# A change to a kernel

A Trainium2 kernel in raw Bass. Each change is traced through the code before it is run; then its result is given, and at the end why.

## The inputs

From the reference program:

~~~python
D_MODEL = 1024
BATCH = 1
SEQ = 256
DEPTH = 2
DEC_BATCH = 8
DEC_SEQ = 4
PAST_LEN = 1024
PAGE_SIZE = 128
N_EVEN = (DEPTH + 1) // 2
N_ODD = DEPTH // 2
D_FF = 2816
EPS = 1e-6
H_A = 8
DH_A = 64
H_IDX = 16
D_IDX = 64
TOPK_MAX = 256
IDX_Q_BLOCK = 64
H_B = 8
DH_B = 64
R_DECAY = 64
R_AAA = 64
R_GATE = 128
D_B_IN = 3 * H_B * DH_B + R_DECAY + R_AAA + R_GATE
LNX_EPS = 64e-5
H_C = 4
DK_C = 64
DV_C = 128
ROPE_BASE = 10000.0
H_D = 4
DK_D = 64
DV_D = 128
CONV_W = 4
CHUNK = 64
D_AB_IN = 3 * H_A * DH_A + H_IDX * D_IDX + D_IDX + H_IDX + D_B_IN
D_AB_OUT = H_A * DH_A + H_B * DH_B
D_CD_IN = 2 * H_C * DK_C + 2 * H_C * DV_C + 2 * H_D * DK_D + 2 * H_D * DV_D + 2 * H_D
D_CD_OUT = H_C * DV_C + H_D * DV_D
kernel_name = 'hybrid_dsa_rwkv7_retnet_mlstm_step'
F32 = jnp.float32
~~~

The reference program's inputs, by name, type and shape:

~~~text
x_prompt: float32 [1, 256, 1024]
x_sample: float32 [8, 4, 1024]
cache_k: float32 [1, 80, 128, 8, 64]
cache_v: float32 [1, 80, 128, 8, 64]
cache_kidx: float32 [1, 80, 128, 64]
state_rwkv: float32 [1, 8, 8, 64, 64]
state_shift: float32 [1, 8, 1792]
state_ret: float32 [1, 8, 4, 64, 128]
state_mlstm_C: float32 [1, 8, 4, 128, 64]
state_mlstm_n: float32 [1, 8, 4, 64]
state_mlstm_m: float32 [1, 8, 4]
state_conv: float32 [1, 8, 3, 512]
page_table: int32 [8, 8]
norm_g: float32 [2, 6, 1024]
ffn_wg: float32 [2, 2, 1024, 2816]
ffn_wu: float32 [2, 2, 1024, 2816]
ffn_wd: float32 [2, 2, 2816, 1024]
ab_w_in: float32 [1, 1024, 4432]
ab_w_out: float32 [1, 1024, 1024]
kidx_g: float32 [1, 64]
rwkv_mu: float32 [1, 1792]
rwkv_w0: float32 [1, 512]
rwkv_w2: float32 [1, 64, 512]
rwkv_a0: float32 [1, 512]
rwkv_a2: float32 [1, 64, 512]
rwkv_g2: float32 [1, 128, 512]
rwkv_kk: float32 [1, 512]
rwkv_ka: float32 [1, 512]
rwkv_rk: float32 [1, 8, 64]
rwkv_lnx_g: float32 [1, 512]
rwkv_lnx_b: float32 [1, 512]
cd_w_in: float32 [1, 1024, 3080]
cd_w_out: float32 [1, 1024, 1024]
ret_gn: float32 [1, 4, 128]
conv_w: float32 [1, 4, 512]
conv_b: float32 [1, 512]
mlstm_if_b: float32 [1, 2, 4]
mlstm_gn: float32 [1, 4, 128]
~~~

## The kernel

This version passes the check below. Parts that the changes do not touch are left out, as marked.

~~~python
from collections import namedtuple
from contextlib import ExitStack
import numpy as np
import concourse.bass as bass
from concourse import mybir
F32 = mybir.dt.float32
I32 = mybir.dt.int32
ALU = mybir.AluOpType
ACT = mybir.ActivationFunctionType
AX_X = mybir.AxisListType.X
P = 128
D_MODEL, D_FF = 1024, 2816
KT = D_MODEL // P
# ... lines 14 to 17 left out
NT = TP + NS
EPS = 1e-6
RING = 4
# ... lines 21 to 23 left out
AHEAD = 3
F32R = mybir.dt.float32r
class Chip:
    def __init__(self, nc, ctx, ins, outs):
        self.nc, self.ctx, self.ins, self.outs = nc, ctx, ins, outs
        self.n_pool = ins["cache_i"].shape[0]
        self.pairs = 0
        self.pairs_sent = 0
        self.downs = 0
        self.downs_sent = 0
        self.presplit = 0
        self.stage_sems = []
        self.stores = 0
        sb, sem = self.sb, self.sem
# ... lines 38 to 44 left out
        self.rstd = sb("rstd", [P, NT])
        self.gains = sb("gains", [P, 12, KT])
        self.ident = sb("ident", [P, P])
        self.ones = sb("ones", [P, P])
        self.half_ones = sb("half_ones", [P, P])
        self.eps = sb("eps", [P, 4])
        self.ring, self.ring_lo = self.two_types("ring", [P, RING, 2, KT, P])
        self.whi = nc.alloc_sbuf_tensor_at("pair_hi", [P, RING, 2, KT, P], F32R, offset=(nc.sbuf_top - size) // 32 * 32)
        self.down, self.down_lo = self.two_types("down", [P, DSLOTS, DK, P])
        self.ring_landed = [sem(f"ring_landed{i}") for i in range(RING)]
        self.down_landed = [sem(f"down_landed{i}") for i in range(DSLOTS)]
        self.pair_masked, self.pair_split = sem("pair_masked"), sem("pair_split")
# ... lines 57 to 62 stand in the diff
        self.tails = 0
        self.post_sum, self.post_sd, self.x_new, self.x_sq, self.pre_sum, self.pre_sd = (
            sem(n) for n in ("post_sum", "post_sd", "x_new", "x_sq", "pre_sum", "pre_sd"))
        self.post_inverse, self.post_spread = sem("post_inverse"), sem("post_spread")
        self.y_done, self.y_squared, self.ysq_added = (sem(n) for n in ("y_done", "y_squared", "ysq_added"))
        self.gate_scaled, self.up_scaled, self.silu_done, self.hidden_done = (
            sem(n) for n in ("gate_scaled", "up_scaled", "silu_done", "hidden_done"))
        self.chain = {e: sem(f"chain_{e}") for e in ("dve", "act", "pool")}
        self.links = {e: 0 for e in ("dve", "act", "pool")}
        psum = ctx.enter_context(nc.psum_tensor("psum", [P, 8, BANK], F32))
        self.banks = [psum[:, i] for i in range(8)]
        self.two_banks = [psum[:, 2 * b:2 * b + 2] for b in range(3)]
# ... lines 75 to 90 left out
    def stage_sem(self, name):
        self.stage_sems.append(self.nc.alloc_semaphore(name=name))
        return self.stage_sems[-1]
# ... lines 94 to 97 left out
    def sem(self, name):
        return self.ctx.enter_context(self.nc.semaphore(name))
    def link(self, engine, which, ins):
        self.links[which] += 1
        ins.then_inc(self.chain[which], 1)
        engine.wait_ge(self.chain[which], self.links[which])
# ... lines 104 to 108 left out
def send_pairs(c, sp, stream, first, n):
    for j in range(first, first + n):
        s = c.pairs_sent % RING
        if c.pairs_sent >= RING:
            sp.wait_ge(c.pair_done, c.pairs_sent - RING + 1)
        sp.dma_start(c.ring[:, s].rearrange("p a k m -> p (a k m)"), stream[j]).then_inc(c.ring_landed[s], 16)
        c.pairs_sent += 1
def send_pair_loop(c, sp, stream, first, rounds):
    sent0 = c.pairs_sent
    with sp.Fori(0, rounds) as i:
        for u in range(RING):
            s = (sent0 + u) % RING
            sp.wait_ge(c.pair_done, i * RING + (sent0 + u - RING + 1))
            sp.dma_start(c.ring[:, s].rearrange("p a k m -> p (a k m)"),
                         stream[bass.ds(i * RING + (first + u), 1)].rearrange("a p n -> (a p) n")
                         ).then_inc(c.ring_landed[s], 16)
    c.pairs_sent += rounds * RING
def send_downs(c, sp, stream, first, n):
    for j in range(first, first + n):
# ... lines 128 to 130 left out
        sp.dma_start(c.down[:, s].rearrange("p k m -> p (k m)"), stream[j]).then_inc(c.down_landed[s], 16)
# ... lines 132 to 134 left out
def act_mask(act, hi, a):
    return act.activation(hi, a, ACT.Copy)
def low_bits(eng, lo, a, hi):
    return eng.tensor_tensor(lo, a, hi.bitcast(F32), ALU.subtract)
def three_products(pe, out, w_hi, w_lo, x_hi, x_lo, start, stop):
    pe.matmul(out, w_hi, x_hi, start=start, stop=False)
    pe.matmul(out, w_hi, x_lo, start=False, stop=False)
    return pe.matmul(out, w_lo, x_hi, start=False, stop=stop)
def split_pair(c, dve, first, u, i=0):
    s = (first + u) % RING
    hi, w, lo = (a[:, s].rearrange("p a k m -> p (a k m)") for a in (c.whi, c.ring, c.ring_lo))
    dve.wait_ge(c.ring_landed[s], 16 * (i + (first + u) // RING + 1))
# ... lines 147 to 152 stand in the diff
    c.presplit = n
def first_round(i):
    return isinstance(i, int) and i == 0
def bank_pair(u, i=0):
    return 2 if first_round(i) and u == 1 else 1 if first_round(i) and u == 0 else u % 2
def pair_products(c, pe, out, first, u, half, k):
    s = (first + u) % RING
    return three_products(pe, out[:, 0:NT], c.whi[:, s, half, k], c.ring_lo[:, s, half, k], c.xhi[:, k], c.xlo[:, k], k == 0, k == KT - 1)
def first_two_pairs(c, pe, first, pre, side_by_side):
    def products_of_high(u, half, k):
        s = (first + u) % RING
        out = c.banks[2 + 2 * u + half][:, 0:NT]
        pe.matmul(out, c.whi[:, s, half, k], c.xhi[:, k], start=(k == 0), stop=False)
        pe.matmul(out, c.ring_lo[:, s, half, k], c.xhi[:, k], start=False, stop=False)
    def product_of_low(u, half, k):
        s = (first + u) % RING
        return pe.matmul(c.banks[2 + 2 * u + half][:, 0:NT], c.whi[:, s, half, k], c.xlo[:, k], start=False, stop=(k == KT - 1))
# ... lines 170 to 176 stand in the diff
        pe.wait_ge(c.xlo_made, KT * pre + k + 1)
        for u in us:
            for half in range(2):
                mm = product_of_low(u, half, k)
            if k == KT - 1:
                mm.then_inc(c.pair_done, 1)
    if side_by_side:
        for k in range(KT):
            tiles((0, 1), k)
    else:
        for u in range(2):
            for k in range(KT):
                tiles((u,), k)
class Pre:
    def __init__(self, c, name, gain, ctx, scratch=None):
        self.c, self.gain, self.nth = c, gain, c.pres
        c.pres += 1
        self.sq = scratch or c.sb(f"sq_{name}", [P, KT, NT], ctx=ctx)
        self.sqsum = c.sb(f"sqsum_{name}", [P, NT], ctx=ctx)
        self.sd = c.sb(f"sd2_{name}", [P, NT], ctx=ctx)
    def act_high(self, act, n):
        c = self.c
        act.activation(c.xhi[:, n], c.x[:, n], ACT.Copy, scale=c.gains[:, self.gain, n:n + 1]).then_inc(c.xhi_made, 1)
    def act_square(self, act, n0, n1):
        act.activation(self.sq[:, n0:n1], self.c.x[:, n0:n1], ACT.Square).then_inc(self.c.x_sq, n1 - n0)
    def act_sd(self, act, bank):
        c = self.c
        act.wait_ge(c.pre_sum, self.nth + 1)
        act.activation(self.sd[:, :], bank[:, 0:NT], ACT.Sqrt, scale=1.0 / D_MODEL,
                       bias=c.eps[:, 0:1]).then_inc(c.pre_sd, 1)
    def dve_low(self, dve, n):
        c = self.c
        dve.wait_ge(c.xhi_made, KT * self.nth + n + 1)
        dve.scalar_tensor_tensor(c.xlo[:, n], c.x[:, n], c.gains[:, self.gain, n:n + 1], c.xhi[:, n].bitcast(F32),
                                 ALU.mult, ALU.subtract).then_inc(c.xlo_made, 1)
    def dve_rstd(self, dve):
# ... lines 213 to 223 stand in the diff
        pool.tensor_tensor(self.sq[:, 0:2], self.sq[:, 0:2], self.sq[:, 2:4], ALU.add).then_inc(c.sq_added, 1)
        pool.wait_ge(c.sq_added, 3 * self.nth + 2)
        pool.tensor_tensor(self.sqsum[:, :], self.sq[:, 0], self.sq[:, 1], ALU.add).then_inc(c.sq_added, 1)
    def pe(self, pe, bank):
        c = self.c
        pe.wait_ge(c.sq_added, 3 * (self.nth + 1))
        pe.matmul(bank[:, 0:NT], c.ones[:, :], self.sqsum[:, :], start=True, stop=True).then_inc(c.pre_sum, 1)
QT = NT // 4
TILES = ((0, 1), (1, 2), (2, 4), (4, 6), (6, 8))
class Tail:
    def __init__(self, c, name, yg, ysq, y2_last, factor, next_gain, ctx, scratch=None):
        self.c, self.yg, self.ysq, self.y2_last, self.factor = c, yg, ysq, y2_last, factor
        self.sd = c.sb(f"sd_{name}", [P, QT], ctx=ctx)
        self.rpost = c.sb(f"rpost_{name}", [P, QT], ctx=ctx)
        self.t = scratch[0] if scratch else c.sb(f"t_{name}", [P, KT, NT], ctx=ctx)
        self.pre = Pre(c, name, next_gain, ctx, scratch[1] if scratch else None) if next_gain is not None else None
        self.done = c.tails
        c.tails += 1
    def pe(self, pe, ysq_added, y_squared, base, bank):
        c = self.c
        pe.wait_ge(ysq_added, (KT - 1) * (self.done + 1))
        for q in range(4):
            pe.matmul(bank[32 * q:32 * q + 32, 0:QT], c.ones[:, 0:32], self.ysq[:, q * QT:q * QT + QT], start=True, stop=False)
        pe.wait_ge(y_squared, base + KT)
        for q in range(4):
            mm = pe.matmul(bank[32 * q:32 * q + 32, 0:QT], c.ones[:, 0:32], self.y2_last[:, q * QT:q * QT + QT], start=False, stop=True)
        mm.then_inc(c.post_sum, 1)
    def pe_between(self, pe, w, a):
        c = self.c
        if self.pre is not None:
            for _ in range(8):
                pe.matmul(c.banks[7][:, 0:NT], w, a, start=True, stop=True)
        pe.wait_ge(c.post_inverse, self.done + 1)
        for q in range(4):
            mm = pe.matmul(c.banks[1][:, q * QT:q * QT + QT], c.ident[:, 32 * q:32 * q + 1].to_broadcast([P, P]), self.rpost[:, :], start=True, stop=True)
        mm.then_inc(c.post_spread, 1)
        if self.pre is not None:
            for _ in range(12):
                pe.matmul(c.banks[7][:, 0:NT], w, a, start=True, stop=True)
    def warm(self, act):
        act.activation(self.sd[:, 0:1], self.c.eps[:, 0:1], ACT.Sqrt)
    def act(self, act, bank):
# ... lines 266 to 268 left out
        act.activation(self.sd[:, :], bank[:, 0:QT], ACT.Sqrt, scale=f2 / D_MODEL,
                       bias=c.eps[:, 0:1] if f2 == 1 else c.eps[:, 1:2]).then_inc(c.post_sd, 1)
        if self.pre is None:
            return
        for n0, n1 in TILES:
            act.wait_ge(c.x_new, KT * self.done + n1)
            for n in range(n0, n1):
                self.pre.act_high(act, n)
            self.pre.act_square(act, n0, n1)
    def dve(self, dve):
        c = self.c
        dve.wait_ge(c.post_sd, self.done + 1)
        dve.reciprocal(self.rpost[:, :], self.sd[:, :]).then_inc(c.post_inverse, 1)
        dve.wait_ge(c.post_spread, self.done + 1)
        def lows(n0, n1):
            if self.pre is not None:
                for n in range(n0, n1):
                    self.pre.dve_low(dve, n)
        def scaled(n0, n1):
            r = c.banks[1][:, 0:NT].rearrange("p (a t) -> p a t", a=1).to_broadcast([P, n1 - n0, NT])
            c.links["dve"] += 1
            dve.tensor_tensor(self.t[:, n0:n1], self.yg[:, n0:n1], r, ALU.mult).then_inc(c.chain["dve"], 1)
        def added(n0, n1):
            dve.wait_ge(c.chain["dve"], c.links["dve"])
            dve.tensor_tensor(c.x[:, n0:n1], c.x[:, n0:n1], self.t[:, n0:n1], ALU.add).then_inc(c.x_new, n1 - n0)
# ... lines 294 to 311 left out
class Stage:
    def __init__(self, sync, tensor, scalar, vector, gpsimd=None):
        self.sync, self.tensor, self.scalar, self.vector, self.gpsimd = sync, tensor, scalar, vector, gpsimd
def together(nc, *stages):
    with nc.Block() as block:
        @block.sync
        def _(sp):
# ... lines 319 to 321 left out
        def _(pe):
            for s in stages:
                s.tensor(pe)
        @block.scalar
        def _(act):
            for s in stages:
                s.scalar(act)
        @block.vector
        def _(dve):
            for s in stages:
                s.vector(dve)
        @block.gpsimd
        def _(pool):
            for s in stages:
# ... lines 336 to 373 stand in the diff
    gain = 6 * (f // 2) + (1 if f % 2 == 0 else 5)
    gu, dn = c.ins["w_gu"][f], c.ins["w_down"][f]
    gate_scaled, up_scaled, silu_done, hidden_done = c.gate_scaled, c.up_scaled, c.silu_done, c.hidden_done
    y_done, y_squared, ysq_added = c.y_done, c.y_squared, c.ysq_added
    pairs0, y0, y1 = FT * f, KT * c.tails, (KT - 1) * c.tails
    first, first_down = c.pairs, c.downs
    rounds, rest = (FT - RING) // RING, (FT - RING) % RING
    loops = (FT - AHEAD) // RING
    with ExitStack() as ctx:
        def sb(n, shape, dt=F32):
            return c.sb(f"{n}{f}", shape, dt, ctx=ctx)
        hfree, hhi = c.two_types(f"hidden_hi{f}", [P, FT, NT], ctx)
# ... lines 386 to 393 left out
    def sync(sp):
        send_pair_loop(c, sp, gu, RING, rounds)
        send_pairs(c, sp, gu, RING + rounds * RING, rest)
# ... lines 397 to 401 left out
        if next_gain is None:
            for g in range(KT // 2):
                sp.wait_ge(c.x_new, KT * tail.done + 2 * g + 2)
                c.store(sp, c.outs["y"][:, 2 * g:2 * g + 2], c.x[:, 2 * g:2 * g + 2])
            stores_done(c, sp)
    def tensor(pe):
        def up_pair(u, i=0):
            pe.wait_ge(c.pair_split, i * RING + (first + u + 1))
            if first_round(i) and u == 3:
                pe.wait_ge(up_scaled, pairs0 + 1)
            elif u > 3 or not first_round(i):
                pe.wait_ge(up_scaled, i * RING + (pairs0 + u - 1))
# ... lines 414 to 423 stand in the diff
            for u in range(RING):
                up_pair(u, i)
        for u in range(FT - FT % RING, FT):
            up_pair(u)
        pe.wait_ge(hidden_done, pairs0 + FT - 2)
        for n in range(KT):
            if n >= 2:
                pe.wait_ge(y_done, y0 + n - 1)
            for h in range(2):
                j = first_down + 2 * n + h
                s = j % DSLOTS
                pe.wait_ge(c.down_split, j + 1)
                for i in range(DK):
# ... lines 437 to 439 left out
                    mm = three_products(pe, c.banks[4 + n % 2][:, 0:NT], dhi[:, j % HSLOTS, i], c.down_lo[:, s, i], hhi[:, k], hlo[:, k],
                                        k == 0, k == FT - 1)
                mm.then_inc(c.down_done, 1)
        tail.pe(pe, ysq_added, y_squared, y0, c.banks[6])
        tail.pe_between(pe, dhi[:, 0, 0], hhi[:, FT - 1])
    def scalar(act):
        pre.act_sd(act, c.banks[6])
# ... lines 447 to 450 left out
        tail.warm(act)
        for n in range(KT):
# ... lines 453 to 455 left out
            act.activation(y2[:, n % 2], c.banks[4 + n % 2][:, 0:NT], ACT.Square).then_inc(y_squared, 1)
            act.activation(yg[:, n], c.banks[4 + n % 2][:, 0:NT], ACT.Copy, scale=c.gains[:, gain, n:n + 1]).then_inc(y_done, 1)
        tail.act(act, c.banks[6])
    def vector(dve):
        def scale(u, i=0):
            b, bank = u % 2, 2 * bank_pair(u, i)
            dve.wait_ge(c.pair_done, i * RING + (first + u + 1))
            dve.tensor_tensor(gate[:, b], c.banks[bank][:, 0:NT], c.rstd[:, :], ALU.mult).then_inc(gate_scaled, 1)
            dve.tensor_tensor(up[:, b], c.banks[bank + 1][:, 0:NT], c.rstd[:, :], ALU.mult).then_inc(up_scaled, 1)
        def mask_hidden(u, i=0):
            dve.wait_ge(c.hidden_raw, i * RING + (pairs0 + u + 1))
            mask(dve, tile(hhi, i * RING + u), tile(hidden, i * RING + u)).then_inc(c.hidden_masked, 1)
        def split_down(i):
            j = first_down + i
            s = j % DSLOTS
            hi, w, lo = (a.rearrange("p k m -> p (k m)") for a in (dhi[:, j % HSLOTS], c.down[:, s], c.down_lo[:, s]))
            dve.wait_ge(c.down_landed[s], 16 * (j // DSLOTS + 1))
            if i >= HSLOTS:
                dve.wait_ge(c.down_done, j - HSLOTS + 1)
# ... lines 475 to 483 stand in the diff
        mask_hidden(0)
        scale(2)
        mask_hidden(1)
        split_pair(c, dve, first, 2 + AHEAD)
        mask_hidden(2)
        for u in range(3, RING):
            scale(u)
            split_pair(c, dve, first, u + AHEAD)
            mask_hidden(u)
        with dve.Fori(1, loops) as i:
            for u in range(RING):
                scale(u, i)
                split_pair(c, dve, first, u + AHEAD, i)
                mask_hidden(u, i)
        for u in range(loops * RING, FT):
            scale(u)
            if u + AHEAD < FT:
                split_pair(c, dve, first, u + AHEAD)
            else:
                split_down(u + AHEAD - FT)
            mask_hidden(u)
        for n in range(AHEAD, 2 * KT):
            split_down(n)
            if next_gain is not None and n % 3 == 1 and n >= 7:
                split_first_pairs(c, dve, first + FT, (n - 4) // 3)
        dve.wait_ge(y_done, y0 + KT)
        tail.dve(dve)
    def gpsimd(pool):
        with pool.Fori(0, FT // 2) as i:
            for b in range(2):
# ... lines 514 to 519 left out
                low_bits(pool, tile(hlo, i * 2 + b), h, tile(hhi, i * 2 + b)).then_inc(hidden_done, 1)
# ... lines 521 to 529 left out
    return Stage(sync, tensor, scalar, vector, gpsimd), tail.pre
def project_pe(c, pe, z_done, npairs, first, pre):
    def one(u, i=0):
        pe.wait_ge(c.pair_split, i * RING + (first + u + 1))
        if first_round(i) and u == 3:
            pe.wait_ge(z_done, 1)
        elif u > 3 or not first_round(i):
            pe.wait_ge(z_done, i * RING + (u - 1))
        for half in range(2):
            for k in range(KT):
                mm = pair_products(c, pe, c.banks[2 * (u % 2) + half], first, u, half, k)
            if first_round(i) and u == 2 and half == 0:
                pre.pe(pe, c.banks[6])
        mm.then_inc(c.pair_done, 1)
    first_two_pairs(c, pe, first, pre.nth, True)
# ... lines 545 to 549 left out
def project_dve(c, dve, z, z_done, npairs, splits, first, pre):
    def take(u, i=0):
        dve.wait_ge(c.pair_done, i * RING + (first + u + 1))
        dve.tensor_tensor(z[:, bass.ds(i * (2 * RING) + 2 * u, 2)] if not first_round(i) else z[:, 2 * u:2 * u + 2],
# ... lines 554 to 556 left out
    split_first_pairs(c, dve, first, AHEAD + 1)
    c.presplit = 0
    pre.dve_rstd(dve)
    take(0)
    take(1)
    split_pair(c, dve, first, 1 + AHEAD)
    for u in range(2, RING):
        take(u)
        split_pair(c, dve, first, u + AHEAD)
    loops = (splits - AHEAD) // RING
    with dve.Fori(1, loops) as i:
        for u in range(RING):
            take(u, i)
            split_pair(c, dve, first, u + AHEAD, i)
    for u in range(loops * RING, npairs):
        take(u)
        if u + AHEAD < splits:
            split_pair(c, dve, first, u + AHEAD)
def project_values(c, pe, pair, tile_done, tiles=(0, 1, 2), ks=range(KT)):
    pe.wait_ge(c.pair_split, pair + 2)
    for i in tiles:
        t0, n = TOK[i]
        for k in ks:
            cols = slice(t0, t0 + n)
            s, half, k0 = (pair + k // 4) % RING, k % 4 // 2, 4 * (k % 2)
            hi, lo = (a[:, s, half, k0:k0 + 4].rearrange("p k m -> p (k m)") for a in (c.whi, c.ring_lo))
            mm = three_products(pe, c.banks[4 + i][0:n, :], c.xhi[:, k, cols], c.xlo[:, k, cols], hi, lo, k == 0, k == KT - 1)
# ... lines 584 to 586 left out
def token_rstd_pe(c, pe, rt_sum):
    for i, (t0, n) in enumerate(TOK):
        mm = pe.matmul(c.banks[7][0:n, i:i + 1], c.rstd[0:1, t0:t0 + n], c.ones[0:1, 0:1], start=True, stop=True)
# ... lines 590 to 600 left out
def recurrence(c, z, ymix, ymix_lo, idx, A, par, zlast, shared, pages, small, out):
    nc = c.nc
    S = {}
    for n in ("mix_loaded", "rows_loaded", "par_loaded", "state_loaded", "shift_ready", "mixed", "lora_in", "lora_sum", "lora_out", "ld_done", "w_done",
# ... lines 605 to 608 left out
        S[n] = c.stage_sem(n + "_rk")
# ... lines 610 to 622 left out
    spare = c.ring[:, :].rearrange("p s a k m -> p (s a k m)")
# ... lines 624 to 645 left out
    B = c.banks
# ... lines 647 to 649 left out
    def half(q):
        return slice(q * 64, q * 64 + 64)
# ... lines 652 to 698 left out
        first = shared[:, 0:14].rearrange("p (j a) -> p j a", a=1)
# ... lines 700 to 717 left out
    def stores(sp):
# ... lines 719 to 721 left out
        send_pairs(c, sp, c.ins["w_ab_out"], 0, 1)
# ... lines 723 to 726 left out
        send_pairs(c, sp, c.ins["w_ab_out"], 1, 3)
# ... lines 728 to 733 left out
    def inputs(dve, ln):
# ... lines 735 to 752 left out
        def scaled(slot_of, a):
            for q in range(2):
                for c0, c1, n in ((0, 4, L), (4, 5, NS)):
                    cols = slice(c0 * L, c0 * L + (c1 - c0) * n)
# ... lines 757 to 776 left out
    def chunks(dve, ln):
# ... lines 778 to 798 left out
        for it in range(1, 6):
            for g, (m0, m1) in enumerate(GROUPS[it > 1]):
# ... lines 801 to 804 left out
            if it == 2:
                dve.wait_ge(A["kv_used"], NB + 5)
                dve.wait_ge(c.ring_landed[out.first % RING], 16 * (out.first // RING + 1))
                mask(dve, c.whi[:, out.first % RING], c.ring[:, out.first % RING]).then_inc(c.pair_masked, 1)
            if it == 3:
                dve.wait_ge(c.pair_masked, out.first + 1)
                low_bits(dve, c.ring_lo[:, out.first % RING], c.ring[:, out.first % RING], c.whi[:, out.first % RING]).then_inc(c.pair_split, 1)
# ... lines 812 to 835 left out
        for q in range(2):
            lo = slice(q * 64, q * 64 + NS)
# ... lines 838 to 854 left out
        def low_part(k):
            dve.wait_ge(out.ymix_high, k + 1)
            low_bits(dve, ymix_lo[:, k], ymix[:, k], c.xhi[:, k]).then_inc(out.ymix_split, 1)
# ... lines 858 to 886 left out
    def decays_out(act):
        act.activation(gate_in, gate_in, ACT.Sigmoid).then_inc(S["lora_in"], 1)
        for h in range(HP):
            act.wait_ge(S["lora_sum"], h + 1)
            act.activation(e1[:, h], c.banks[h][:, 0:NT], ACT.Sigmoid, bias=w0[:, h:h + 1]).then_inc(S["lora_out"], 1)
# ... lines 892 to 897 left out
    def decays(act):
        act.wait_ge(S["kk_max"], 2)
        act.activation(rows8, rows8, ACT.Sqrt).then_inc(S["root_done"], 1)
# ... lines 901 to 904 left out
    def chunks_out(act):
# ... lines 906 to 923 left out
        for it in range(1, 6):
            src, dst = (it - 1) % 2, it % 2
            for g, (m0, m1) in enumerate(GROUPS[it > 1]):
# ... lines 927 to 956 left out
        act.activation(lw[0:8, 0, 0:1], c.eps[0:8, 0:1], ACT.Sqrt)
        act.wait_ge(out.ymix_made, 1)
        for k_ in range(4):
            act_mask(act, c.xhi[:, k_], ymix[:, k_]).then_inc(out.ymix_high, 1)
# ... lines 961 to 964 left out
        act.activation(rows8, B[6][0:8, 0:NT], ACT.Sqrt, scale=1.0 / 64, bias=c.eps[0:8, 3:4]).then_inc(S["root_done"], 1)
        act.wait_ge(S["var_all"], HP)
        for h in range(HP):
            act.wait_ge(out.ymix_made, 2 + h)
            act_mask(act, c.xhi[:, 4 + h], ymix[:, 4 + h]).then_inc(out.ymix_high, 1)
    def decay_products(pe):
# ... lines 971 to 973 left out
        for h in range(HP):
            pe.matmul(c.banks[h][:, 0:NT], wa2[0:64, h * P:h * P + P], decay_in, start=True, stop=True).then_inc(S["lora_sum"], 1)
# ... lines 976 to 992 left out
    def value_products(pe):
# ... lines 994 to 1000 left out
        for c_ in range(CH):
# ... lines 1002 to 1004 left out
            for q in range(2):
                lo = (1 - q) * 64
                for h in range(HP):
                    mm = pe.matmul(B[1 + c_ % 3][lo:lo + n, h * L:h * L + L], v[:, h, c_ * L:c_ * L + n],
                                   c.ident[:, half(q)], start=True, stop=True)
            mm.then_inc(S["act_grp"], 1)
    def chunk_products(pe):
        pe.wait_ge(S["bk_done"], 1)
        pe.wait_ge(S["lora_out"], 3 * HP)
        for c_ in range(CH):
            pe.wait_ge(S["act_out"], CH + c_ - 2)
            for h in range(HP):
                mm = pe.transpose(B[1 + (CH + c_) % 3][:, h * P:h * P + P], BK[:, h, c_].rearrange("p a l -> p (a l)"), c.ident[:, :])
# ... lines 1018 to 1054 left out
        for it in range(1, 6):
            src, dst = (it - 1) % 2, it % 2
            n0 = n
# ... lines 1058 to 1061 left out
            for g, (m0, m1) in enumerate(groups):
# ... lines 1063 to 1077 left out
            n = n0
            for g, (m0, m1) in enumerate(groups):
# ... lines 1080 to 1093 left out
        for h in range(HP):
            pe.matmul(B[h][:, 0:NT], c.half_ones[:, :], e2[:, h], start=True, stop=True).then_inc(S["kk_sum"], 1)
# ... lines 1096 to 1139 left out
        for h, q in both:
            mm = pe.matmul(B[4][q * 64:q * 64 + NS, h * L:h * L + L], I0[half(q), h, 0], c.ident[half(q), half(q)], start=True, stop=True)
# ... lines 1142 to 1159 left out
        for h, q in both:
            mm = pe.matmul(B[7][half(q), h * NS:h * NS + NS], c.ident[half(q), half(q)], I0[half(q), h, 1], start=False, stop=True, skip_group_check=True)
# ... lines 1162 to 1170 left out
        for h in range(HP):
            pe.matmul(B[h][:, 0:NT], c.half_ones[:, :], yT[:, h], start=True, stop=True).then_inc(S["mean_sum"], 1)
# ... lines 1173 to 1210 left out
QW = KS + 8
# ... lines 1212 to 1215 left out
class IndexKeys:
    def __init__(self, c, ctx):
        self.table = c.sb("table", [1, NB * NPG], I32, ctx=ctx)
        self.keys = c.sb("index_keys", [P, NB, PAST], ctx=ctx)
        self.table_loaded, self.landed = c.stage_sem("table_loaded"), c.stage_sem("index_keys_landed")
        self.par_loaded = c.stage_sem("par_loaded_ds")
# ... lines 1222 to 1232 left out
def dsa_stage(c, z, vtok, ymix, ymix_lo, idx, pre, joined):
    nc = c.nc
    npairs, stream, first = 16, c.ins["w_ab"], c.pairs
    assert first % RING == 2
    z_done, v_sum, rt_ready, v_done = (
        c.stage_sem(n + "_ab") for n in ("z_done", "v_sum", "rt_ready", "v_done"))
    c.limit = nc.sbuf_top
    S = {n: c.stage_sem(n + "_ds") for n in (
# ... lines 1241 to 1245 left out
    kv_landed = [c.stage_sem(f"kv_landed{i}") for i in range(6)]
    S["par_loaded"] = idx.par_loaded
    with ExitStack() as ctx:
# ... lines 1249 to 1273 left out
        iq, wq, sq = (quarters[:, i * QW:(i + 1) * QW] for i in range(3))
# ... lines 1275 to 1283 left out
        ring_kv = c.ring[:, :].rearrange("p (s u) a k m -> p s (u a k m)", s=2)
# ... lines 1285 to 1300 left out
        B = c.banks
        q, k, qz_src, ki = z[:, 0:4], z[:, 4:8], z[:, 8:16], z[:, 30]
        def half(u):
            return slice(u * 64, u * 64 + 64)
        def quarter(s):
            return slice(s * NS, s * NS + NS)
        def sync(sp):
# ... lines 1308 to 1316 left out
            send_pair_loop(c, sp, stream, RING, 3)
            send_pairs(c, sp, stream, 16, 2)
# ... lines 1319 to 1323 left out
            sp.wait_ge(c.pair_done, first + npairs)
# ... lines 1325 to 1331 left out
            sp.wait_ge(c.pair_done, first + npairs + 2)
# ... lines 1333 to 1356 left out
        def gpsimd(pool):
            pool.wait_ge(z_done, 1)
            pool.memset(qi[:, :, :, :, :], 0.0).then_inc(S["qz_zero"], 1)
            pool.wait_ge(c.pair_done, first + npairs + 2)
# ... lines 1361 to 1371 left out
        def tensor(pe):
            def values_in(i, ks):
                project_values(c, pe, first + npairs, lambda i, mm: mm.then_inc(*((v_sum, 1) if i < 2 else (c.pair_done, 2))), (i,), ks)
# ... lines 1375 to 1388 left out
            pe.matmul(B[0][:, 0:NT], c.half_ones[:, :], kisq[:, :], start=True, stop=True).then_inc(S["ki_sum"], 1)
            pe.wait_ge(S["par_loaded"], 112)
            for t in range(2):
                pe.matmul(B[1][:, t * 16:t * 16 + 16], z[0:16, 31, t * P:t * P + P], c.ident[0:16, 0:16], start=True, stop=True)
# ... lines 1393 to 1434 left out
            def probs_out(h):
# ... lines 1436 to 1438 left out
                for kt in range(2):
                    for t in range(2):
                        mm = pe.transpose(B[2 + h % 2][:, kt * TP + t * P:kt * TP + t * P + P], pa[:, h % 2, t, kt * P:kt * P + P], c.ident[:, :])
# ... lines 1442 to 1452 left out
            def key_scores(g):
# ... lines 1454 to 1461 left out
                for ch, (c0, w) in enumerate(CHUNKS):
# ... lines 1463 to 1470 left out
            for h in range(8):
# ... lines 1472 to 1478 left out
                for t in range(2):
                    mm = pe.matmul(out[t], c.ident[:, :], mp[:, t], start=False, stop=True, skip_group_check=True)
# ... lines 1481 to 1502 left out
            def weights_transposed(g):
                pe.wait_ge(S["ss_norm"], g + 1)
                for m in range(3):
# ... lines 1506 to 1508 left out
                    for j in range(4 * m, min(4 * m + 4, 9)):
                        w = P if j < 8 else NS
                        mm = pe.transpose(B[m][0:w, (j - 4 * m) * P:(j - 4 * m + 1) * P], sc[:, g, j * P:j * P + w], c.ident[:, :])
                    mm.then_inc(S["st_sum"], 1)
            def heads_transposed(g):
                pe.wait_ge(S["pv_out"], g + 1)
                for h in range(HP):
                    mm = pe.transpose(B[6 * g][:, h * P:h * P + P], pa_flat[:, g, h * P:h * P + P], c.ident[:, :])
                mm.then_inc(S["pv_sum"], 1)
            def sample_values(seqs, js):
                g = seqs[0] // 4
                for j in js:
                    for b in seqs:
                        cols = slice(32 * (b % 4), 32 * (b % 4) + 32)
# ... lines 1523 to 1559 left out
        def scalar(act):
# ... lines 1561 to 1569 left out
            def value_rows(i):
# ... lines 1571 to 1573 left out
                else:
                    act.wait_ge(c.pair_done, first + npairs + 2)
# ... lines 1576 to 1579 left out
            for i, (t0, n) in enumerate(TOK):
# ... lines 1581 to 1583 left out
            act.activation(kisd[:, :], B[0][:, 0:NT], ACT.Sqrt, scale=1.0 / 64, bias=c.eps[:, 0:1]).then_inc(S["ki_sd"], 1)
# ... lines 1585 to 1600 left out
            def keys_out(g):
                for ch, (c0, w) in enumerate(CHUNKS):
# ... lines 1603 to 1646 left out
        def vector(dve):
# ... lines 1648 to 1715 left out
            def top_eight(i):
                if i:
                    dve.wait_ge(S["ts_rep"], i)
                dve.max(sq[:, 8 * i:8 * i + 8], wq).then_inc(S["ts_max"], 1)
                if i < QW // 8 - 1:
                    dve.wait_ge(S["ts_max"], i + 1)
                    dve.match_replace(out=wq, in_to_replace=sq[:, 8 * i:8 * i + 8], in_values=wq, imm_value=TAKEN).then_inc(S["ts_rep"], 1)
            def merge_quarters():
                dve.wait_ge(S["ts_max"], QW // 8)
                dve.tensor_copy(moved[quarter(0)], sq[quarter(1), 8:QW])
                ln(dve.tensor_copy(moved[quarter(2)], sq[quarter(3), 8:QW]))
                dve.scalar_tensor_tensor(pa_[quarter(0)], moved[quarter(0)], -1.0, sq[quarter(0), 0:KS], ALU.mult, ALU.max)
                ln(dve.scalar_tensor_tensor(pa_[quarter(2)], sq[quarter(2), 0:KS], -1.0, moved[quarter(2)], ALU.mult, ALU.min))
# ... lines 1729 to 1749 left out
            def select():
                dve.tensor_scalar(n_equal[:, :], n_above[:, :], -1.0, float(KS), ALU.mult, ALU.add)
                ln(dve.tensor_tensor_scan(rank[:, :], c.ones[0:NS, 0:1].to_broadcast([NS, KEYS]), iss[:, :], 0.0, ALU.mult, ALU.add))
# ... lines 1753 to 1775 left out
            def masked(g):
                for ch, (c0, w) in enumerate(CHUNKS):
# ... lines 1778 to 1804 left out
    return Stage(sync, tensor, scalar, vector, gpsimd)
# ... lines 1806 to 1808 left out
class CdParams:
    def __init__(self, c, ctx):
# ... lines 1811 to 1815 left out
        self.loaded = c.stage_sem("cd_params_loaded")
# ... lines 1817 to 1832 left out
    def load(self, c, eng):
        for t, src in self.loads:
            eng.dma_start(t[:], c.ins[src]).then_inc(self.loaded, 16)
def cd_stage(c, z, vtok, ymix, ymix_lo, params, pre, out):
    npairs, stream, first = 8, c.ins["w_cd"], c.pairs
    assert first % RING == 0
    z_done, v_sum, rt_sum, rt_ready, v_done, gates_raw = (
        c.sem(n + "_cd") for n in ("z_done", "v_sum", "rt_sum", "rt_ready", "v_done", "gates_raw"))
    GATES, VC, VD, OUT = npairs, npairs + 1, npairs + 3, npairs + 5
    ymix_made, ymix_high, ymix_split = out.ymix_made, out.ymix_high, out.ymix_split
    states_stored, wt_made = out.slot_free, c.sem("wt_made_cd")
    S = {n: c.sem(n + "_cm") for n in (
# ... lines 1845 to 1849 left out
    with ExitStack() as ctx:
# ... lines 1851 to 1857 left out
        spare = c.ring[:, :].rearrange("p s a k m -> p (s a k m)")
# ... lines 1859 to 1865 left out
        n0 = spare2[0:NB, 5376:5632]
# ... lines 1867 to 1896 left out
        B = c.banks
        vc, vd = vtok[:, 0:3], vtok[:, 3:6]
        Q, K, GC, OG = z[:, 0:2], z[:, 2:4], z[:, 4:8], z[:, 12:16]
        def half(u):
            return slice(u * 64, u * 64 + 64)
# ... lines 1902 to 1905 left out
        def sync(sp):
            send_pairs(c, sp, stream, RING, npairs - RING)
            sp.wait_ge(c.pair_done, c.pairs_sent - RING + 1)
            s = c.pairs_sent % RING
            sp.dma_start(c.ring[:, s, 0].rearrange("p k m -> p (k m)"), c.ins["w_gates"]).then_inc(c.ring_landed[s], 16)
            c.pairs_sent += 1
            for dst, src in ((n0[:, :], "n0"), (n0t[:, :, :], "n0t")):
                sp.dma_start(dst, c.ins[src]).then_inc(S["n_loaded"], 16)
            send_pairs(c, sp, stream, npairs, 4)
            def out_pair(u):
                slot = (first + OUT + u) % RING
                sp.dma_start(c.ring[:, slot].rearrange("p a k m -> p (a k m)"), c.ins["w_cd_out"][u]).then_inc(c.ring_landed[slot], 16)
            sp.wait_ge(c.pair_done, first + VC + 2)
            sp.dma_start(rs0, c.ins["rs0"]).then_inc(S["rs_loaded"], 16)
            out_pair(0)
            sp.wait_ge(c.pair_done, first + VD + 2)
# ... lines 1922 to 1945 left out
        def gpsimd(pool):
# ... lines 1947 to 1953 left out
            pool.wait_ge(c.pair_done, first + VD + 1)
            pool.memset(VB_rows[:, :, :, :], 0.0).then_inc(S["padded"], 1)
        def vector(dve):
            def ln(ins):
                c.link(dve, "dve", ins)
            def take(u):
                dve.wait_ge(c.pair_done, first + u + 1)
                dve.tensor_tensor(z[:, 2 * u:2 * u + 2], c.two_banks[bank_pair(u, 0 if u < RING else 1)][:, :, 0:NT],
                                  c.rstd[:, :].rearrange("p (a t) -> p a t", a=1).to_broadcast([P, 2, NT]), ALU.mult).then_inc(z_done, 1)
            def split_gates():
                s = (first + GATES) % RING
                dve.wait_ge(c.ring_landed[s], 16 * ((first + GATES) // RING + 1))
                mask(dve, c.whi[:, s, 0], c.ring[:, s, 0]).then_inc(c.pair_masked, 1)
                dve.wait_ge(c.pair_masked, first + GATES + 1)
                low_bits(dve, c.ring_lo[:, s, 0], c.ring[:, s, 0], c.whi[:, s, 0]).then_inc(c.pair_split, 1)
# ... lines 1969 to 1981 left out
            dve.wait_ge(c.pair_done, first + GATES + 1)
            dve.tensor_tensor(gx, B[0][32:36, 0:NT], c.rstd[32:36, :], ALU.mult)
            ln(dve.tensor_tensor(gu, B[0][0:4, 0:NT], c.rstd[0:4, :], ALU.mult))
            dve.wait_ge(params.loaded, 16 * params.n)
# ... lines 1986 to 2110 left out
            def low_part(h):
                dve.wait_ge(ymix_high, h + 1)
                low_bits(dve, ymix_lo[:, h], ymix[:, h], c.xhi[:, h]).then_inc(ymix_split, 1)
# ... lines 2114 to 2142 left out
            dve.wait_ge(c.pair_masked, first + OUT + 2)
            s1 = (first + OUT + 1) % RING
            low_bits(dve, c.ring_lo[:, s1], c.ring[:, s1], c.whi[:, s1]).then_inc(c.pair_split, 1)
# ... lines 2146 to 2149 left out
            dve.tensor_tensor(n0[:, :], n0[:, :], B[3][0:NB, 0:256], ALU.add).then_inc(S["n_out"], 1)
# ... lines 2151 to 2158 left out
        def scalar(act):
            def value_rows(w, i):
# ... lines 2161 to 2163 left out
                else:
                    act.wait_ge(c.pair_done, first + (VC, VD)[w] + 2)
# ... lines 2166 to 2175 left out
            act.activation(ge, ge, ACT.Ln, bias=c.ones[0:4, 0:1]).then_inc(S["gate_ln"], 1)
# ... lines 2177 to 2201 left out
            def deviation(i, bank):
                act.wait_ge(S["var_sum"], i + 1)
                act.activation(sd_rows[i][0:8], B[bank][0:8, 0:NT], ACT.Sqrt, scale=1.0 / P, bias=c.eps[0:8, 2:3]).then_inc(S["var_sd"], 1)
# ... lines 2205 to 2214 left out
            def high_part(h):
                act.wait_ge(ymix_made, h + 1)
                act_mask(act, c.xhi[:, h], ymix[:, h]).then_inc(ymix_high, 1)
# ... lines 2218 to 2225 left out
            act.wait_ge(c.ring_landed[s1], 16 * ((first + OUT + 1) // RING + 1))
            act.wait_ge(c.pair_masked, first + OUT + 1)
            act_mask(act, c.whi[:, s1], c.ring[:, s1]).then_inc(c.pair_masked, 1)
# ... lines 2229 to 2239 left out
        def tensor(pe):
            sg_ = dict(skip_group_check=True)
            BLOCKS = ((0, TP, 0, P), (TP, P, P, P), (ST_COLS, NS, TP, NS))
            def values(w, tiles):
                project_values(c, pe, first + (VC, VD)[w], lambda i, mm: mm.then_inc(*((v_sum, 1) if i < 2 else (c.pair_done, 2))), tiles)
            project_pe(c, pe, z_done, npairs, first, pre)
            pe.wait_ge(c.pair_split, first + GATES + 1)
# ... lines 2247 to 2249 left out
            mm.then_inc(c.pair_done, 1)
            token_rstd_pe(c, pe, rt_sum)
            values(0, (0,))
            pe.wait_ge(params.loaded, 16 * params.n)
# ... lines 2254 to 2328 left out
            for h in range(4):
                pe.wait_ge(S["y_out"], h + 1)
                pe.matmul(B[h][:, 0:NT], c.ones[:, :], hN[:, h], start=True, stop=True).then_inc(S["mean_sum"], 1)
# ... lines 2332 to 2368 left out
            for hp in range(2):
# ... lines 2370 to 2390 left out
                for h in two:
                    pe.matmul(B[2 * h + 1][:, TP:NT], c.ones[half(h % 2), :], qn[half(h % 2), hp], start=False, stop=True, **sg_).then_inc(S["num_sum"], 1)
            def mean(h, bank):
                pe.wait_ge(S["h_done"], h - 3)
                pe.matmul(B[bank][:, 0:NT], c.ones[:, :], hN[:, h], start=True, stop=True).then_inc(S["mean_sum"], 1)
# ... lines 2396 to 2437 left out
class JoinedOut:
    def __init__(self, c, name, first, ymix_lo, banks):
        self.c, self.name, self.first, self.ymix_lo, self.banks = c, name, first, ymix_lo, banks
        self.pairs_split = 4 if name == "ab_out" else 2
        self.out_sum, self.slot_free = c.sem(f"out_sum_{name}"), c.sem(f"states_stored_{name}")
        self.ymix_made, self.ymix_high, self.ymix_split = (c.sem(f"ymix_{n}_{name}") for n in ("made", "high", "split"))
    def product(self, pe, n, k):
        c, s = self.c, (self.first + n // 2) % RING
        if k == 0:
            pe.wait_ge(c.pair_split, self.first + n // 2 + 1)
# ... lines 2448 to 2451 left out
        if k == KT - 1:
            mm.then_inc(*((c.pair_done, 1) if n % 2 else (self.out_sum, 1)))
def out_stage(c, name, ymix, ymix_lo, gain, next_gain, prefetch, sent=0, joined=None):
    y_done, y_squared, ysq_added = c.y_done, c.y_squared, c.ysq_added
    y0, y1 = KT * c.tails, (KT - 1) * c.tails
    if joined is None:
        out_sum, ymix_high, ymix_split = c.sem(f"out_sum_{name}"), c.sem(f"ymix_high_{name}"), c.sem(f"ymix_split_{name}")
# ... lines 2459 to 2461 left out
    first = c.pairs
# ... lines 2463 to 2472 left out
    def tensor(pe):
        for n in range(own, KT):
            s = (first + n // 2) % RING
            if n % 2 == 0:
                pe.wait_ge(c.pair_split, first + n // 2 + 1)
# ... lines 2478 to 2484 left out
            mm.then_inc(*((c.pair_done, 1) if n % 2 else (out_sum, 1)))
        tail.pe(pe, ysq_added, y_squared, y0, c.banks[6])
        tail.pe_between(pe, ymix_lo[:, KT - 1, 0:P], ymix_lo[:, KT - 1])
    def scalar(act):
        if joined is None:
            for k in range(KT):
                act_mask(act, c.xhi[:, k], ymix[:, k]).then_inc(ymix_high, 1)
        tail.warm(act)
        for n in range(KT):
            if n % 2:
                act.wait_ge(c.pair_done, first + n // 2 + 1)
# ... lines 2496 to 2499 left out
            act.activation(y2[:, n % 2], c.banks[out_banks[n]][:, 0:NT], ACT.Square).then_inc(y_squared, 1)
            act.activation(yg[:, n], c.banks[out_banks[n]][:, 0:NT], ACT.Copy, scale=c.gains[:, gain, n:n + 1]).then_inc(y_done, 1)
        tail.act(act, c.banks[6])
    def vector(dve):
        if joined is None:
            for k in range(KT):
                dve.wait_ge(ymix_high, k + 1)
                low_bits(dve, ymix_lo[:, k], ymix[:, k], c.xhi[:, k]).then_inc(ymix_split, 1)
# ... lines 2508 to 2524 left out
def program(nc, ins, outs):
    with ExitStack() as ctx:
# ... lines 2527 to 2542 left out
        start, pre = start_stage(c, 0, first_prefetch)
        ffn0, pre = ffn_stage(c, 0, pre, 2, pair_prefetch("w_ab"))
# ... lines 2545 to 2555 left out
        ffn1, pre = ffn_stage(c, 1, pre, 6, ffn_prefetch(2))
        ffn2, pre = ffn_stage(c, 2, pre, 8, pair_prefetch("w_cd"))
# ... lines 2558 to 2566 left out
        ffn3, _ = ffn_stage(c, 3, pre, None, lambda sp, u: None)
# ... lines 2568 to 2672 left out
def lay_out(i):
# ... lines 2674 to 2685 left out
    m["eps"] = np.tile(np.array([EPS, 4 * EPS, 1e-5, 64e-5], np.float32), (P, 1))
# ... lines 2687 to 2715 left out
def kernel(**inputs):
# ... lines 2717 to 2721 left out
    ins = {name: nc.dram_tensor(f"in_{name}", a.shape, _mybir.dt.from_np(a.dtype), kind="ExternalInput").ap()
# ... lines 2723 to 2728 left out
~~~

## The check

Each version is built for the chip and then run in the instruction-level simulator with its race detector on. The run must end, and the outputs must be finite and agree with the reference within bounds. A version can fail by a data race, a semaphore race, a deadlock, NaN or inf, wrong values, a read of memory that it has not written, or a refusal by the build. The simulator fills memory that was never written with NaN and refuses most reads of bytes that still belong to an earlier tile.

## Change 1, to the kernel above

~~~diff
--- before.py
+++ after.py
@@ -57,6 +57,7 @@
         self.down_masked, self.down_split = sem("down_masked"), sem("down_split")
         self.xhi_made, self.xlo_made, self.sq_added = sem("xhi_made"), sem("xlo_made"), sem("sq_added")
         self.hidden_raw, self.hidden_masked = sem("hidden_raw"), sem("hidden_masked")
+        self.half_split = sem("half_split")
         self.pair_done = sem("pair_done")
         self.down_done = sem("down_done")
         self.stored = sem("stored")
@@ -147,6 +148,15 @@
     mask(dve, hi, w).then_inc(c.pair_masked, 1)
     dve.wait_ge(c.pair_masked, i * RING + (first + u + 1))
     low_bits(dve, lo, w, hi).then_inc(c.pair_split, 1)
+def round_pair(c, act, first, u):
+    s = (first + u) % RING
+    act.wait_ge(c.ring_landed[s], 16 * ((first + u) // RING + 1))
+    act.wait_ge(c.pair_masked, first + u)
+    act_mask(act, c.whi[:, s], c.ring[:, s]).then_inc(c.pair_masked, 1)
+def low_pair(c, dve, first, u):
+    s = (first + u) % RING
+    dve.wait_ge(c.pair_masked, first + u + 1)
+    low_bits(dve, c.ring_lo[:, s], c.ring[:, s], c.whi[:, s]).then_inc(c.pair_split, 1)
 def split_first_pairs(c, dve, first, n):
     for u in range(c.presplit, n):
         split_pair(c, dve, first, u)
@@ -170,7 +180,9 @@
     def tiles(us, k):
         pe.wait_ge(c.xhi_made, KT * pre + k + 1)
         for u in us:
-            if k == 0:
+            if k == 0 and not side_by_side:
+                pe.wait_ge(c.half_split, u + 1)
+            elif k == (0 if side_by_side else KT // 2):
                 pe.wait_ge(c.pair_split, first + u + 1)
             for half in range(2):
                 products_of_high(u, half, k)
@@ -213,11 +225,17 @@
         c = self.c
         dve.wait_ge(c.pre_sd, self.nth + 1)
         c.link(dve, "dve", dve.reciprocal(c.rstd[:, :], self.sd[:, :]))
+    def dve_sums(self, dve):
+        c = self.c
+        dve.wait_ge(c.x_sq, KT)
+        dve.tensor_tensor(self.sq[:, 0:4], self.sq[:, 0:4], self.sq[:, 4:8], ALU.add).then_inc(c.sq_added, 1)
+        dve.wait_ge(c.sq_added, 1)
+        dve.tensor_tensor(self.sq[:, 0:2], self.sq[:, 0:2], self.sq[:, 2:4], ALU.add).then_inc(c.sq_added, 1)
+        dve.wait_ge(c.sq_added, 2)
+        dve.tensor_tensor(self.sqsum[:, :], self.sq[:, 0], self.sq[:, 1], ALU.add).then_inc(c.sq_added, 1)
     def pool(self, pool):
         c = self.c
         pool.wait_ge(c.xlo_made, KT * (self.nth + 1))
-        if self.nth == 0:
-            pool.wait_ge(c.pair_split, 2)
         pool.wait_ge(c.x_sq, KT * (self.nth + 1))
         pool.tensor_tensor(self.sq[:, 0:4], self.sq[:, 0:4], self.sq[:, 4:8], ALU.add).then_inc(c.sq_added, 1)
         pool.wait_ge(c.sq_added, 3 * self.nth + 1)
@@ -336,38 +354,77 @@
                 if s.gpsimd is not None:
                     s.gpsimd(pool)
 def start_stage(c, gain, prefetch):
-    loaded, gains_loaded = c.stage_sem("const_loaded"), c.stage_sem("gains_loaded")
-    x_loaded = [c.stage_sem(f"x_loaded{i}") for i in range(KT // 2)]
+    c.const_loaded, half_landed = c.stage_sem("const_loaded"), c.stage_sem("half_landed")
+    x_loaded = [c.stage_sem(f"x_loaded{i}") for i in range(3)]
     with ExitStack() as ctx:
         pre = Pre(c, "start", gain, ctx)
+    H = KT // 2
+    warm = c.whi[:, 3, 0].rearrange("p k m -> p (k m)")
+    stream = c.ins["w_gu"][0]
+    halves = [slice(0, H), slice(H, KT)]
+    parts = ((0, 2), (2, 4), (4, 8))
+    warm_set, half_masked = c.links["dve"] + 1, c.links["act"] + 1
+    c.links["dve"] += 1
+    c.links["act"] += 2
     def sync(sp):
-        sp.dma_start(c.gains[:], c.ins["gains"]).then_inc(gains_loaded, 16)
-        for i in range(KT // 2):
-            sp.dma_start(c.x[:, 2 * i:2 * i + 2], c.ins["x"][:, 2 * i:2 * i + 2]).then_inc(x_loaded[i], 16)
-            if i == 0:
-                send_pairs(c, sp, c.ins["w_gu"][0], 0, 1)
+        first = stream[0].rearrange("p (a k m) -> p a k m", a=2, k=KT)
+        sp.dma_start(c.gains[:], c.ins["gains"]).then_inc(x_loaded[0], 16)
+        for i, (n0, n1) in enumerate(parts):
+            sp.dma_start(c.x[:, n0:n1], c.ins["x"][:, n0:n1]).then_inc(x_loaded[i], 16)
+            if i < 2:
+                sp.dma_start(c.ring[:, 0, :, halves[i]], first[:, :, halves[i]]).then_inc(c.ring_landed[0] if i else half_landed, 16)
+        c.pairs_sent = 1
         prefetch(sp)
+        for t, n in ((c.ident, "ident"), (c.half_ones, "half_ones")):
+            sp.dma_start(t[:], c.ins[n]).then_inc(c.const_loaded, 16)
     def scalar(act):
-        for t, n in ((c.ones, "ones"), (c.eps, "eps"), (c.ident, "ident"), (c.half_ones, "half_ones")):
-            act.dma_start(t[:], c.ins[n]).then_inc(loaded, 16)
-        act.wait_ge(gains_loaded, 16)
-        for g in range(KT // 2):
-            act.wait_ge(x_loaded[g], 16)
-            for n in (2 * g, 2 * g + 1):
+        def round_half(u, i):
+            if u or i:
+                act.wait_ge(c.ring_landed[u], 16)
+            else:
+                act.wait_ge(half_landed, 16)
+            act_mask(act, c.whi[:, u, :, halves[i]], c.ring[:, u, :, halves[i]]).then_inc(c.pair_masked if i else c.chain["act"], 1)
+        for t, n in ((c.ones, "ones"), (c.eps, "eps")):
+            act.dma_start(t[:], c.ins[n]).then_inc(c.const_loaded, 16)
+        act.wait_ge(c.chain["dve"], warm_set)
+        act.activation(pre.sd[:, 0:1], warm[:, 0:1].bitcast(F32), ACT.Sqrt)
+        for g, (n0, n1) in enumerate(parts):
+            act.wait_ge(x_loaded[g], 16 if g else 32)
+            for n in range(n0, n1):
                 pre.act_high(act, n)
-            pre.act_square(act, 2 * g, 2 * g + 2)
-        act.wait_ge(loaded, 64)
+            if g < 2:
+                round_half(0, g)
+        pre.act_square(act, 0, 4)
+        round_half(1, 0)
+        round_half(1, 1)
+        pre.act_square(act, 4, 8)
+        round_pair(c, act, 0, 2)
+        act.wait_ge(c.pair_done, 1)
+        round_pair(c, act, 0, 3)
+        act.wait_ge(c.const_loaded, 64)
     def tensor(pe):
-        pe.wait_ge(loaded, 64)
+        pe.wait_ge(c.chain["dve"], warm_set)
+        for _ in range(28):
+            pe.matmul(c.banks[7][:, 0:NT], warm[:, 0:P], warm[:, 0:NT], start=True, stop=True)
     def vector(dve):
-        dve.wait_ge(gains_loaded, 16)
-        for n in (0, 1):
-            pre.dve_low(dve, n)
-        split_first_pairs(c, dve, 0, 1)
-        for n in range(2, KT):
-            pre.dve_low(dve, n)
-        dve.wait_ge(loaded, 64)
-    return Stage(sync, tensor, scalar, vector, pre.pool), pre
+        def low_half(u, i):
+            if i:
+                dve.wait_ge(c.pair_masked, u + 1)
+            else:
+                dve.wait_ge(c.chain["act"], half_masked + u)
+            h = halves[i]
+            low_bits(dve, c.ring_lo[:, u, :, h], c.ring[:, u, :, h], c.whi[:, u, :, h]).then_inc(c.pair_split if i else c.half_split, 1)
+        dve.memset(warm[:, 0:NT].bitcast(F32), 1.0).then_inc(c.chain["dve"], 1)
+        for g, (n0, n1) in enumerate(parts):
+            for n in range(n0, n1):
+                pre.dve_low(dve, n)
+            if g < 2:
+                low_half(0, g)
+        low_half(1, 0)
+        low_half(1, 1)
+        pre.dve_sums(dve)
+        c.presplit = 2
+    return Stage(sync, tensor, scalar, vector), pre
 def tile(a, n):
     return a[:, n] if isinstance(n, int) else a[:, bass.ds(n, 1)].rearrange("p a t -> p (a t)")
 def ffn_stage(c, f, pre, next_gain, prefetch):
@@ -414,10 +471,13 @@
             for half in range(2):
                 for k in range(KT):
                     mm = pair_products(c, pe, c.banks[2 * (u % 2) + half], first, u, half, k)
-                if first_round(i) and u == 2 and half == 0:
+                if first_round(i) and u == 2 and half == 0 and f > 0:
                     pre.pe(pe, c.banks[6])
             mm.then_inc(c.pair_done, 1)
         first_two_pairs(c, pe, first, pre.nth, f > 0)
+        if f == 0:
+            pe.wait_ge(c.const_loaded, 64)
+            pre.pe(pe, c.banks[6])
         for u in range(2, RING):
             up_pair(u)
         with pe.Fori(1, FT // RING) as i:
@@ -475,9 +535,15 @@
             mask(dve, hi, w).then_inc(c.down_masked, 1)
             dve.wait_ge(c.down_masked, j + 1)
             low_bits(dve, lo, w, hi).then_inc(c.down_split, 1)
-        split_first_pairs(c, dve, first, AHEAD + 1)
+        if f == 0:
+            dve.wait_ge(c.const_loaded, 64)
+            low_pair(c, dve, first, 2)
+            pre.dve_rstd(dve)
+            low_pair(c, dve, first, 3)
+        else:
+            split_first_pairs(c, dve, first, AHEAD + 1)
+            pre.dve_rstd(dve)
         c.presplit = 0
-        pre.dve_rstd(dve)
         scale(0)
         scale(1)
         split_pair(c, dve, first, 1 + AHEAD)
~~~

### Trace

1. The hunks in order.
 - `Chip` gains the semaphore `half_split`.
 - `round_pair` (ACT: `whi` slot, `pair_masked`) and `low_pair` (DVE: `ring_lo` slot, `pair_split`) are added.
 - `tiles` waits `half_split` at k = 0 and `pair_split` at k = 4 when not side by side.
 - `dve_sums` is added on `sq`, `sqsum`, `sq_added`. `Pre.pool` loses its nth == 0 wait.
 - `start_stage` is rewritten: pair 0 comes in two half DMAs (`half_landed`, `ring_landed[0]`), x in three parts, `warm` lies in `whi[:, 3, 0]`, 28 matmuls go into bank 7, rounding moves to ACT, the stage has no Pool part.
 - In `ffn_stage` f == 0, `pre.pe` follows `first_two_pairs`, and DVE runs `low_pair` 2, `dve_rstd`, `low_pair` 3.

2. Loads. `gains` and x part 0 both add 16 to `x_loaded[0]`. ACT waits `16 if g else 32`, the full total of two DMAs in flight, so no partial completion can satisfy it. Parts 1 and 2 have their own semaphores. DVE lost its `gains_loaded` wait. Its first read of gains is in `dve_low(0)`, after `xhi_made` ≥ 1, which ACT raises only after the 32. That covers x too.

3. Pair 0 halves. DMA i = 0 fills k 0..3 and adds to `half_landed`; i = 1 fills k 4..7 and adds to `ring_landed[0]`. `round_half(0, 0)` waits the former, `round_half(0, 1)` the latter. Shapes are [P, 2, 4, 128] on both sides; k and m are contiguous within each a. `ring_landed[0]` still counts 16 for pair 0, so pair 4's wait for 32 in `split_pair` keeps its meaning. `c.pairs_sent = 1` replaces the increment of `send_pairs`.

4. Chain counts, assuming both start at 0. `warm_set` = 1 and links["dve"] becomes 1; `half_masked` = 1 and links["act"] becomes 2. The memset brings DVE's chain to 1, and the later `c.link` in `dve_rstd` waits for 2. ACT raises its chain in `round_half(0,0)` and `round_half(1,0)`, to 1 and 2; `low_half(u, 0)` waits 1 + u. The numbers match.

5. Can `pair_masked`, now raised by two engines, be met by the wrong increment? ACT: half (0,1) → 1, half (1,1) → 2, `round_pair` 2 waits 2 → 3, `round_pair` 3 waits 3 → 4. DVE's first own mask is `split_pair(4)`, after `low_pair(3)`, which waits 4. That mask makes 5. DVE increments therefore cannot precede ACT's fourth.

6. Does PE read a half too early? Pair 0: k = 0 waits `half_split` ≥ 1, raised after `ring_lo[:, 0, :, 0:4]` is written; `whi` of that half precedes through the ACT chain. k = 4 waits `pair_split` ≥ 1, from `low_half(0, 1)`. Pair 1: 2 and 2. Only `low_half(u, 0)` raises `half_split`, so the counts hold. `low_half` reads `ring` and writes its low parts after ACT's mask of the same half.
 If `two_types` gives one memory two types, ACT's read is still finished first through chain or `pair_masked`.

7. `warm`. DVE writes NT columns of `whi[:, 3, 0]`; NT must fit the slot's 1024, and it fits a bank since bank products already use 0:NT. ACT and PE both wait chain["dve"] ≥ 1 before reading. The next writer is ACT's `round_pair(…, 3)`. Could PE still be reading? `act.wait_ge(c.pair_done, 1)` precedes it, and that increment hangs on a later matmul; the Trainium skill's TensorE page says matmuls start and end in program order. The WAR is closed. ACT's own read came earlier on a strict FIFO engine and completes before `xhi_made`, hence before PE's `pair_done`.
 Bank 7 is not among banks 2..5 of the first pairs, 6 of the sums or 0..3 of later pairs. Nothing reads the warm result.

8. Operands. The memset goes through `bitcast(F32)` with 1.0, and PE reads the bytes as F32R. A float32r matmul whose input was written under another type could meet a builder check; the Trainium skill does not say. 1.0 has no low bits, so the value is exact. Half-slot operands on ACT and DVE have at most three free dims, which reduce to [2][512]. Matmul operands are 128 by NT.

9. Squares. `act_square(0, 4)` and `(4, 8)` add 4 + 4 = 8; `dve_sums` waits `x_sq` ≥ 8, then `sq_added` 1 and 2, and ends at 3. PE waits 3 * (0 + 1). Pool for nth = 1 waits from 4 up, after `xlo_made` ≥ 16, which DVE raises long after its three sums. The removed Pool waits (`xlo_made`, `pair_split` 2) guarded only the sums that moved.

10. `Pre`'s buffers are released when the `ExitStack` ends, as was the case before, so ffn0's buffers may overlay `sq`, `sqsum`, `sd`. Who writes there early? DVE's `scale(0)` comes after `dve_rstd`, which waits `pre_sd`, after `pre_sum`, after PE's read of `sqsum`, after DVE's reads of `sq`. Pool's printed products need hidden tiles, which follow `scale`. Left-out lines 514 to 519 hold Pool's own waits. The early ACT warm write to `sd[:, 0:1]` precedes `act_sd`, which waits `pre_sum`; that comes after DVE's wait on `x_sq` 8, raised by ACT's later squares.

11. Constants. Four DMAs add 16 each to `const_loaded`: ones and eps from ACT, ident and half_ones from SP. The waits at 64 by PE before `c.ones`, by ACT before `c.eps` and by DVE all ask for the total. `prefetch(sp)` comes before ident. Its body is left out; pairs 1 to 3 need no `pair_done` wait since `pairs_sent` < 4.
 The former Pool wait on `pair_split` 2 shows that start and ffn0 share one block, because start's own DVE raised only 1. The stage semaphore is thus alive in ffn0.

12. Deadlock walk.
 - ACT: highs 0-1, half (0,0), highs 2-3, half (0,1), highs 4-7, squares, pair 1, squares, pair 2, then `pair_done` 1.
 - PE's pair 0 needs 8 highs, 8 lows, `half_split` 1 and `pair_split` 1. DVE gives these before `dve_sums`. No step of that needs ACT beyond highs and `pair_masked` 1. ACT goes on.
 - PE's pair 1 needs `pair_split` 2, raised before `dve_sums`, then `sq_added` 3 and 64, then `pre_sum` 1.
 - ACT `act_sd` gives `pre_sd`. DVE waits there having done `low_pair(2)` (`pair_masked` 3). Then `low_pair(3)` needs 4, already raised.
 - PE `up_pair(2)` needs `pair_split` 3 and writes banks 0 and 1; `up_pair(3)` needs 4 and `up_scaled` 1, from `scale(0)` after `low_pair(3)`. No cycle.

13. Later trips. `split_pair(4)` waits `ring_landed[0]` ≥ 32, whose DMA waited `pair_done` ≥ 1; `pair_masked` 5 and `pair_split` 5 match first + u + 1. The loops from i = 1 keep their formulas. For f > 0 both branches leave the former order; `c.presplit` = 0 follows in each case. The semaphore total stays level: six start semaphores before, five plus `half_split` now.

14. No fault was found. The riskiest new access is ACT's overwrite of the warm tile in `whi[:, 3]`, closed by `act.wait_ge(c.pair_done, 1)`. What remains is a build check on the F32-written, F32R-read tile and the hidden `first_prefetch`. The forecast is that the version will pass.

Verdict before the run: it passes the check (chance of passing: 82 in 100).

### Result

The version passed the check. It also gave the right result on a Trainium2 chip.

## Why change 1 passed

A near version failed with a data race:

~~~text
RaceCondition: Single-core race (core 0)
WRITE(pair_hi_62) without proper synchronization with prior op READ(pair_hi_62) which is PE instruction #28, but this WRITE is only synchronized with PE instructions through #0.
Prior Instruction I-1309 :  PE Matmult out=[dt.float32@psum_set+3584:[[4096, 128], [1, 288]]] in=[dt.float32r@pair_hi_62_set+6144:[[8192, 128], [1, 288]], dt.float32r@pair_hi_62_set+6144:[[8192, 128], [1, 128]]] start_tensor_calc=True stop_tensor_calc=True tile_size=(128, 128) tile_position=(0, 0) 
[cut]
~~~

From that version to this one:

~~~diff
--- before.py
+++ after.py
@@ -400,4 +400,5 @@
         pre.act_square(act, 4, 8)
         round_pair(c, act, 0, 2)
+        act.wait_ge(c.pair_done, 1)
         round_pair(c, act, 0, 3)
         act.wait_ge(c.const_loaded, 64)
~~~

The change puts PE's warm-up operand in bytes that a weight pair needs later: `warm = c.whi[:, 3, 0]...`. PE's 28 matmuls read it, and ACT later overwrites slot 3 with `round_pair(c, act, 0, 3)`. Inside `round_pair`, the waits on `c.ring_landed[s]` and `c.pair_masked` speak only of DMA and of ACT's own masks. Neither tells ACT that PE has finished.

The added `act.wait_ge(c.pair_done, 1)` does. In the code, pair 0's last matmul raises `pair_done` and stands after the warm-up on PE. The Trainium skill's TensorE page says MATMULs start and complete in program order, so all 28 reads are over by then.

The near version lacks exactly this line. Its message names a WRITE of `pair_hi_62` against PE instruction #28, synchronized only through #0. The read starts at element 6144 of an 8192-element row, which is 3 × 2048, slot 3. Its output at psum+3584 is 7 × 512, bank 7. The writer is not named; it is likely ACT's mask of slot 3.

The wait makes no cycle: pair 0's products need only ACT's high parts and its two half masks, all issued before it.

The trace in hindsight. The forecast was right. Step 7 decided it: it asked whether PE could still be reading `warm` and closed this with `act.wait_ge(c.pair_done, 1)` and PE's program order, the very line that the near version lacks. Step 12 checked that the wait cannot deadlock.

Recounted: `x_loaded[0]` 32, `const_loaded` 64, `pair_masked` 1 to 4 on ACT and 5 on DVE, `x_sq` 8, `sq_added` 3, semaphores six before and after. Step 12 leaves one thing out: pair 0's products need more from ACT than the highs and `pair_masked` 1, because `low_half(0, 0)` also waits for ACT's chain at 1. `round_half(0, 0)` raises it before the added wait, so the conclusion holds. 

Step 8's doubt about bytes set as F32 and read as F32R is settled by the passing build and run. Steps 10 and 11 rested partly on left-out lines (Pool's waits, `first_prefetch`), and step 4 assumed chains that start at 0; the pass shows no fault there.

To carry over. When warm-up work borrows a buffer that real data fills later, check that the later writer is ordered, directly or through another engine, after the borrowing engine's last read: by a wait on a semaphore which that engine raises with that read, with a later matmul or other compute instruction, or with or behind a drain, or by a barrier that drains that engine; waits on DMA arrival or on the writer's own earlier steps do not cover it unless that DMA or step was itself issued after such a wait or barrier.
